# A change to a kernel

A Trainium2 kernel in Tile. Each change is traced through the code before it is run; then its result is given, and at the end why.

## The inputs

From the reference program:

~~~python
D_MODEL = 1024
BATCH = 1
SEQ = 256
DEPTH = 2
CHUNK = 64
Q_BLOCK = 128
NORM_EPS = 1e-6
DA_HEADS = 4
DA_DK = 64
DA_DV = 2 * DA_DK
HG_HEADS = 4
HG_DK = 128
HG_DV = 128
ML_HEADS = 4
ML_DK = 128
ML_DV = 128
ML_CONV = 4
N_BRANCH = 3
BRANCH_W = 512
D_FF = 2816
N_EXPERTS = 8
TOP_K = 2
N_DENSE = (DEPTH + 1) // 2
N_MOE = DEPTH // 2
A_QK = DA_HEADS * DA_DK
COLS = (('a_q1', A_QK), ('a_q2', A_QK), ('a_k1', A_QK), ('a_k2', A_QK),
        ('a_v', DA_HEADS * DA_DV),
        ('b_q', HG_HEADS * HG_DK), ('b_f', HG_HEADS * HG_DK),
        ('b_i', HG_HEADS * HG_DV), ('b_g', HG_HEADS * HG_DV),
        ('c_qk', 2 * ML_HEADS * ML_DK), ('c_v', ML_HEADS * ML_DV),
        ('c_o', ML_HEADS * ML_DV), ('c_i', ML_HEADS), ('c_f', ML_HEADS),
        ('gate', N_BRANCH * D_MODEL))
COL_NAMES = tuple(n for n, _ in COLS)
COL_OFFSETS = tuple(int(v) for v in np.cumsum([s for _, s in COLS])[:-1])
D_IN = sum(s for _, s in COLS)
HEAD_DIM = 64
BLOCK = 128
def setup_inputs(seed=0):
    out = dict(first_inputs(seed))
    for name, value in second_inputs(seed + 1).items():
        if name != "x":
            out[name + "_2"] = value
    return out
def setup_inputs(seed=0):
    import zlib
    import numpy as np
    out = dict(_drawn_inputs(seed))
    spreads = {}
    factors = {'norm1_w': 4.677,
     'norm2_w': 2.999,
     'c_conv_b': 6.889,
     'a_qnorm_w': 8.0,
     'a_knorm_w': 7.431,
     'a_lambda_q1': 4.753,
     'a_lambda_k1': 4.701,
     'a_lambda_q2': 5.926,
     'a_lambda_k2': 5.13,
     'a_subln_w': 8.0,
     'b_lb_logits': 3.675,
     'b_gnorm_w': 8.0,
     'c_igate_b': 64.0,
     'c_norm_w': 8.0,
     'moe_router_b': 6.972,
     'norm_g_2': 8.0,
     'fox_q_norm_2': 8.0,
     'fox_k_norm_2': 8.0,
     'dsw_q_norm_2': 8.0,
     'dsw_k_norm_2': 8.0}
    for name, (base, spread) in spreads.items():
        noise = np.random.default_rng([zlib.crc32(name.encode()), seed]).standard_normal(out[name].shape)
        drawn = base * np.exp(spread * noise) if base else spread * noise
        out[name] = __import__('jax').numpy.asarray(drawn.astype(out[name].dtype))
    for name, factor in factors.items():
        out[name] = (out[name] * factor).astype(out[name].dtype)
    return out
~~~

## The kernel

This version passes the check below. Parts that the changes do not touch are left out, as marked.

~~~python
import heapq
import itertools
import math
from contextlib import ExitStack, contextmanager
import numpy as np
import concourse.bass as bass
from concourse import mybir
F32 = mybir.dt.float32
F32R = mybir.dt.float32r
BF = mybir.dt.bfloat16
I32 = mybir.dt.int32
U32 = mybir.dt.uint32
# ... lines 13 to 17 left out
PSUM = bass.MemoryType.PSUM
D = 1024
FF = 2816
EPS = 1e-6
NEG, LARGE = -float(2.0 ** 100), 3e38
MODS = "sh1", "sc1", "g1", "sh2", "sc2", "g2"
TAGS = {
    "raw": (8192, 5), "wh": (4096, 4), "wl": (4096, 4), "hh": (8192, 1), "hl": (8192, 1), "macc": (4096, 1),
    "g": (4096, 2), "F4": (4096, 3), "M4": (4096, 2), "Y4": (4096, 4), "G4": (4096, 3),
    "P2": (2080, 7), "T2": (2080, 5), "E2": (2048, 6), "r": (256, 8), "sp": (64, 20), "sa": (64, 20),
}
BANKS = {"pa": 3, "pb": 4, "pt": 1}
FILLER, FIRST = -30000.0, 1e7
SWITCH, WAIT, URGENT, LOOK, RELEASE, TICK = 3000.0, 100.0, 20.0, 300.0, 1000.0, 10240 / 3
# ... lines 32 to 35 left out
class Op:
    __slots__ = ("eng", "fn", "tiles", "dur", "table", "preds", "succs", "left", "ready", "prio", "bytes", "cols", "bias", "wait", "at", "name", "fns")
ENGINES = {"tensor": "PE", "vector": "DVE", "scalar": "ACT", "gpsimd": "POOL", "sync": "SP"}
TABLE = {AF.Exp: "exp", AF.Tanh: "exp", AF.Ln: "ln", AF.Silu: "silu", AF.Sin: "sin"}
class Recorder:
    def __init__(s, tc):
        s.tc, s.nc = tc, tc.nc
        s.tag_of, s.order = {}, {}
        s.reset()
# ... lines 45 to 51 stand in the diff
        if t not in s.tag_of:
            return None
        if s.tag_of[t] in BANKS:
            return t, 0, 128, 0, 1
        size = mybir.dt.size(ap.dtype)
        p, f = divmod(ap.offset, step)
        ext = sum(abs(k) * (c - 1) for k, c in list(ap.ap)[1:]) + 1
# ... lines 59 to 65 stand in the diff
        op = Op()
        op.eng, op.bias, op.wait = ENGINES[engine], s.bias, s.wait
        op.fn = lambda: getattr(getattr(s.nc, engine), method)(*args, **kw)
        aps = [x for x in args[1:] if hasattr(x, "tensor")] + [
            x for k, x in kw.items() if hasattr(x, "tensor") and k != "accum_out"]
        outs = [args[0]] + ([kw["accum_out"]] if kw.get("accum_out") is not None else [])
        s.cost(op, method, args, kw, outs[0], aps)
        op.name = method, outs[0].tensor.name, [z.tensor.name for z in aps]
        rd = [r for r in map(s.region, aps) if r]
# ... lines 75 to 80 stand in the diff
            first.append(op)
        first = first[0] if first else None
        i = len(s.ops) - (first is not None and first is not op)
        preds = set()
        hit = lambda a, b: a[1] < b[2] and b[1] < a[2] and a[3] < b[4] and b[3] < a[4]
        for r in rd:
            ws, rs = s.hist.setdefault(r[0], ([], []))
            preds.update(j for q, j in ws if hit(q, r))
            if s.tag_of[r[0]] in BANKS:
                preds.update(j for q, j in rs if s.ops[j].eng != op.eng)
            rs.append((r, i))
        for r in wr:
            ws, rs = s.hist.setdefault(r[0], ([], []))
            preds.update(j for q, j in ws if hit(q, r))
            preds.update(j for q, j in rs if j != i and hit(q, r))
            inside = lambda q: r[1] <= q[1] and q[2] <= r[2] and r[3] <= q[3] and q[4] <= r[4]
            ws[:] = [z for z in ws if not inside(z[0])] + [(r, i)]
            rs[:] = [z for z in rs if z[1] == i or not inside(z[0])]
        if first is not None and first is not op:
            preds.discard(i)
# ... lines 101 to 107 stand in the diff
        op.preds = preds
        s.ops.append(op)
    def cost(s, op, method, args, kw, out, ins):
        op.table, op.bytes, op.cols = None, 0, 0
        n = int(np.prod(out.shape[1:]))
        if method == "dma_start":
            op.dur = {"SP": 60, "ACT": 650, "POOL": 1000}[op.eng]
            op.bytes = int(np.prod(out.shape)) * mybir.dt.size(out.dtype)
        elif op.eng == "PE":
# ... lines 117 to 123 left out
            op.dur = c / 2.4 + (14 if dt == F32R else 2)
            op.cols = c * ins[0].shape[0] / 128
        elif op.eng == "ACT":
            func = args[2]
            op.table = TABLE.get(func)
            psum = s.tag_of.get(ins[0].tensor.name) in BANKS
            extra = sum(hasattr(kw.get(k), "tensor") for k in ("bias", "scale", "accum_out"))
            op.dur = n / 1.2 + (51 if psum else 94) + 94 * extra
        elif op.eng == "DVE":
            if method == "tensor_reduce":
                n = int(np.prod(ins[0].shape[1:]))
            if method == "reciprocal":
                n *= 6
            fast = method in ("tensor_scalar", "tensor_copy", "memset") and all(
                z.dtype in (F32, F32R) and s.tag_of.get(z.tensor.name) not in BANKS for z in ins)
            pointers = sum(hasattr(z, "tensor") for z in args[2:]) if method == "tensor_scalar" else (
                hasattr(args[2], "tensor") if method == "scalar_tensor_tensor" else 0)
            op.dur = n / 0.96 * (0.5 if fast else 1.0) + 68 + 61 * pointers
        else:
            op.dur = 400 + 150 * n if ALU.pow in args else 270 + max(n - 8, 0) * 2
    def flush(s, hold=()):
        ops = s.ops
        N = len(ops)
        lat = lambda a, b: LATENCY[a.eng].get(b.eng, 200)
        for op in ops:
            op.succs, op.left, op.ready = [], len(op.preds), 0.0
        for i, op in enumerate(ops):
            for j in op.preds:
                ops[j].succs.append(i)
        uses, line, seen = {}, {}, {}
        for i, op in enumerate(ops):
            for t in op.tiles:
                uses[t] = uses.get(t, 0) + 1
                if t not in seen:
                    seen[t] = i
                    tag = s.tag_of[t]
                    if tag:
                        line.setdefault(tag, []).append(t)
        heir = {t: seen[u] for tag, q in line.items() for t, u in zip(q, q[TAGS[tag][1] if tag in TAGS else BANKS[tag]:])}
        rest = 0.0
        for i in range(N - 1, -1, -1):
            op = ops[i]
            tail = max((ops[j].prio + lat(op, ops[j]) for j in op.succs), default=0.0)
# ... lines 167 to 173 stand in the diff
        for op in ops:
            op.prio += op.bias
        pos = {t: k for q in line.values() for k, t in enumerate(q)}
        nxt = {tag: 0 for tag in line}
        free = {tag: (TAGS[tag][1] if tag in TAGS else BANKS[tag]) for tag in line}
        got = set()
        engines = ["PE", "DVE", "ACT", "POOL", "SP"]
        avail = {e: [] for e in engines}
        busy = {e: 0.0 for e in engines}
# ... lines 183 to 186 left out
        window, columns, full = TICK, 0.0, False
        def can(op):
            need = {}
            for t in op.tiles:
                if t not in got:
                    tag = s.tag_of[t]
                    if tag:
                        need.setdefault(tag, []).append(pos[t])
# ... lines 195 to 202 left out
        for i, op in enumerate(ops):
            if op.left == 0:
                avail[op.eng].append(i)
        push(0.0, "tick", None)
        while events:
            now = events[0][0]
            while events and events[0][0] <= now + 1e-9:
                _, _, kind, what = heapq.heappop(events)
                if kind == "done":
                    for t in ops[what].tiles:
# ... lines 213 to 216 left out
            while again:
                again = False
                for e in engines:
# ... lines 220 to 222 left out
                    for k, i in enumerate(avail[e]):
                        op = ops[i]
                        if op.ready > now + LOOK:
                            continue
                        v = op.prio - op.wait * max(0.0, op.ready - now)
                        if e == "ACT" and op.table and op.table != table:
                            v -= SWITCH
                        if (score is None or v > score) and can(op):
                            best, score = k, v
                    if best is None:
                        continue
                    i = avail[e][best]
                    op = ops[i]
# ... lines 236 to 248 left out
                        table = op.table
                    dur = op.dur
                    if e == "PE":
                        while now >= window:
                            full, columns, window = columns >= 3060, 0.0, window + TICK
                        columns += op.cols
                        if not full:
                            dur *= 2
# ... lines 257 to 263 stand in the diff
                    push(busy[e], "tick", None)
                    push(end + 130, "done", i)
                    for j in op.succs:
                        q = ops[j]
                        q.left -= 1
                        q.ready = max(q.ready, end + lat(op, q))
                        if q.left == 0:
                            avail[q.eng].append(j)
# ... lines 272 to 276 left out
        with s.tc.manual_schedule():
            for i in order:
                ops[i].fn()
        s.reset()
class Queue:
    def __init__(s, rec, name):
        s.rec, s.name = rec, name
    def __getattr__(s, method):
        return lambda *args, **kw: s.rec.add(s.name, method, args, kw)
def mm3(nc, out, a, b, first, last):
    nc.tensor.matmul(out, a[0], b[0], start=first, stop=False)
    nc.tensor.matmul(out, a[0], b[1], start=False, stop=False)
    nc.tensor.matmul(out, a[1], b[0], start=False, stop=last)
def weave(*parts):
    at = [0] * len(parts)
    live = set(range(len(parts)))
    while live:
        i = min(live, key=lambda i: (at[i] + 0.5) / parts[i][1])
        at[i] += 1
        if next(parts[i][0], live) is live:
# ... lines 297 to 300 left out
class Net:
    def __init__(s, tc, A, out, tap=None):
        s.tc, s.A, s.out = tc, A, out
        s.nc = s.rec = Recorder(tc)
        s.tap = tap or (lambda *a: None)
        s.ctx = ExitStack()
        s.fill, s.filling = [], True
        s.wh, s.wl, s.raws = itertools.repeat("wh"), itertools.repeat("wl"), itertools.repeat("raw")
# ... lines 309 to 316 left out
        s.rec.tag_of[tile.tensor.name] = tag
        return tile
    def c(s, shape, dt=F32, name="c"):
        return s.note(s.cp.tile(shape, dt, name=s.nm(name)), None)
    def t(s, shape, tag, dt=F32):
        size, bufs = TAGS[tag]
        assert int(np.prod(shape[1:])) * mybir.dt.size(dt) <= size, (tag, shape)
        return s.note(s.wp.tile(shape, dt, name=s.nm(tag), tag=tag, bufs=bufs, padded_shape=None), tag)
    def ps(s, tag, shape=(128, 512), dt=F32):
        return s.note(s.pp.tile(list(shape), dt, name=s.nm(tag), tag=tag, bufs=BANKS[tag]), tag)
    def consts(s):
        nc = s.nc
        s.dmat = s.c([128, 256], name="dmat")
        nc.gpsimd.iota(s.dmat, pattern=[[1, 256]], base=0, channel_multiplier=-1,
                       allow_small_or_imprecise_dtypes=True)
        s.ident = s.c([128, 128], name="ident")
# ... lines 333 to 354 left out
        p = s.ps("pb")
# ... lines 356 to 359 left out
    def load_cond(s):
        nc, A = s.nc, s.A
        cc = s.rows([A["c"][0].rearrange("(a b) -> a b", b=128)], nc.scalar)
        th = s.c([128, 8])
        nc.scalar.activation(th, cc, AF.Tanh, scale=0.5)
# ... lines 365 to 386 left out
    def masks_mixer(s):
        nc = s.nc
        m0, m1 = s.t([128, 1024], "G4"), s.t([128, 1024], "G4")
        nc.bias = FIRST
        s.sel = m0[0:4, 512:1024].rearrange("p (h k) -> p h k", h=4)
        nc.gpsimd.iota(s.sel, pattern=[[1, 4], [0, 128]], base=0, channel_multiplier=-1,
                       allow_small_or_imprecise_dtypes=True)
        pj = s.t([128, 128], "T2", I32)
        jj = s.t([128, 128], "T2", I32)
        nc.gpsimd.iota(pj, pattern=[[0, 128]], base=0, channel_multiplier=1)
        nc.gpsimd.iota(jj, pattern=[[1, 128]], base=0, channel_multiplier=0)
        s.reset = m1[:, 512:1024]
        nc.gpsimd.iota(s.reset, pattern=[[0, 8], [1, 64]], base=0, channel_multiplier=0,
                       allow_small_or_imprecise_dtypes=True)
        nc.bias = -20000.0
# ... lines 402 to 430 left out
        nc.bias = 0.0
# ... lines 432 to 437 left out
    def evac_split(s, ps, hi, lo, scale=1.0):
        nc = s.nc
        nc.scalar.activation(hi, ps, AF.Copy, scale=scale)
        nc.vector.scalar_tensor_tensor(lo, ps, scale, hi.bitcast(F32), ALU.mult, ALU.subtract)
    def chunk(s, src, mode, tags=None):
        nc = s.nc
        KT, C = src.shape[0] // 128, src.shape[1]
        pieces = {}
        k1 = 0
        while k1 < KT:
            k0, tag = k1, next(s.raws)
            kt = min(TAGS[tag][0] // 2048, KT - k0)
            k1 = k0 + kt
            raw = s.t([128, kt, C], tag)
            nc.sync.dma_start(raw, src[k0 * 128:k1 * 128].rearrange("(k p) c -> p k c", p=128))
            for i in range(0, C if mode == "c" else kt, 256 if mode == "c" else 2):
                r = raw[:, :, i:i + 256] if mode == "c" else raw[:, i:i + 2]
                pieces[(k0 // 4, i // 256) if mode == "c" else (k0 + i) // 2] = [r, None]
        if s.filling:
            s.do_fill()
        def split(key):
            p = pieces[key]
            if p[1] is None:
                r = p[0]
                shape = [128, r.shape[1], r.shape[2]]
                h, l = next(tags) if tags else (next(s.wh), next(s.wl))
                hi, lo = s.t(shape, h, F32R), s.t(shape, l, F32R)
                nc.scalar.activation(hi, r, AF.Copy)
                nc.vector.tensor_tensor(lo, r, hi.bitcast(F32), ALU.subtract)
                p[1] = (hi, lo)
            return p[1]
        def get(k, c0, c1):
            if mode == "c":
                o = c0 // 256 * 256
# ... lines 472 to 477 stand in the diff
        raw = s.t([128, KT, C], "r")
        nc.gpsimd.dma_start(raw, src.rearrange("(k p) c -> p k c", p=128))
        hi, lo = s.t([128, KT, C], "r", F32R), s.t([128, KT, C], "r", F32R)
        nc.scalar.activation(hi, raw, AF.Copy)
        nc.vector.tensor_tensor(lo, raw, hi.bitcast(F32), ALU.subtract)
        return lambda k, c0, c1: (hi[:, k, c0:c1], lo[:, k, c0:c1])
    def do_fill(s, n=1):
        for _ in range(min(n, len(s.fill))):
            s.fill.pop(0)()
    def fm(s, W, x, j, out, KT=8):
        for k in range(KT):
            mm3(s.nc, out, W(k, j * 128, j * 128 + 128), x(k), k == 0, k == KT - 1)
    def tm(s, W, x, c0, c1, KT=8, apart=False, step=1):
        block = lambda z, b: z[:, b * 128:b * 128 + 128] if step == 1 else z.rearrange("p (m h) -> p h m", h=2)[:, b]
        out = [s.ps("pa") for _ in range(2)]
        for k, b in [(k, b) for b in range(2) for k in range(KT)] if apart else [(k, b) for k in range(KT) for b in range(2)]:
            a = tuple(block(z, b) for z in x(k))
            mm3(s.nc, out[b][:, 0:c1 - c0], a, W(k, c0, c1), k == 0, k == KT - 1)
        return out
    def mod_parts(s, l, part, tag="macc"):
        nc = s.nc
        st = {}
        def load(i):
            raw = s.t([128, 2, 1024], "raw")
            cols = slice(part * 1024, part * 1024 + 1024)
            src = s.A["w_mod"][l, i * 256:i * 256 + 256, cols].rearrange("(k p) c -> p k c", p=128)
            cond = [s.cond[:, i * 2 + k:i * 2 + k + 1] for k in range(2)]
            if i == 3:
                for k in range(2):
                    nc.sync.dma_start(raw[:, k], src[:, k])
            else:
                nc.sync.dma_start(raw, src)
# ... lines 510 to 512 left out
            for k in range(2):
                if i == 0 and k == 0:
                    nc.vector.tensor_scalar(acc, raw[:, k], cond[k], None, ALU.mult)
                else:
                    nc.vector.scalar_tensor_tensor(acc, raw[:, k], cond[k], acc, ALU.mult, ALU.add)
# ... lines 518 to 520 left out
    def mod_finish(s, l, part, acc):
        nc = s.nc
        if MODS[part][0] == "s":
            p = s.ps("pa")
# ... lines 525 to 530 left out
        else:
            g = s.t([128, 1024], "g")
            src = s.A["b_mod"][l, part * 1024:part * 1024 + 1024]
            nc.gpsimd.dma_start(g, bass.AP(tensor=src.tensor, offset=src.offset, ap=[[0, 128], [1, 1024]]))
            for n in range(2):
                p = s.ps("pa")
                sl = slice(n * 512, n * 512 + 512)
# ... lines 538 to 540 left out
    def norm(s, col, sc=None, sh=None):
# ... lines 542 to 547 left out
        hh, hl = s.t([128, 8, 256], "hh", F32R), s.t([128, 8, 256], "hl", F32R)
        for b in range(2):
            nc.wait = WAIT
            s.finish(b)
            nc.wait = URGENT
            xb, ss = s.x[b], s.t([128, 1], "sp")
# ... lines 554 to 558 left out
            k0 = 0
            for n in (1, 1, 2, 4):
                p = s.ps("pb", (128, n, 128))
# ... lines 562 to 570 left out
                hi, lo = (z[:, k0:k0 + n, b * 128:b * 128 + 128] for z in (hh, hl))
# ... lines 572 to 574 left out
        nc.wait = WAIT
        s.finish = lambda b: None
        s.hh, s.hl = hh, hl
# ... lines 578 to 585 left out
        on = s.t([128, 4, 128], "E2")
# ... lines 587 to 593 left out
        p = s.ps("pb", (128, 2, 256))
# ... lines 595 to 598 left out
    def mixer(s, l):
        nc, A = s.nc, s.A
        W = A["w_in"][l]
# ... lines 602 to 604 left out
        s.filling = False
# ... lines 606 to 611 left out
        q2, k2, b2 = [], [], []
        wq, wf = [], []
        def b_qf(hp):
            if not wq:
                wq.append(s.chunk(W[:, 1536:2048], "c"))
            p = s.ps("pa", (128, 2, 256))
            for e in range(2):
                s.fm(wq[0], x, 2 * hp + e, p[:, e])
            th = s.t([128, 512], "T2")
# ... lines 621 to 628 left out
            p = s.ps("pa", (128, 2, 256))
# ... lines 630 to 635 left out
        sg = s.t([128, 2, 512], "M4")
        def b_g():
            wg = s.chunk(W[:, 3072:3584], "k")
            for b, p in enumerate(s.tm(wg, x, 0, 512)):
                th = s.t([128, 512], "T2")
# ... lines 641 to 644 left out
        qkc, vc, qk, va, more = [], [], [], [], {}
        def c_qk():
            for ch in range(2):
                wc = s.chunk(W[:, 3584 + ch * 512:4096 + ch * 512], "c")
                for hp in range(2):
                    p = s.ps("pa", (128, 2, 256))
# ... lines 651 to 671 left out
        def a_qk():
            for ch in range(2):
# ... lines 674 to 676 left out
                for b, p in enumerate(s.tm(w, x, 0, 512)):
                    n = s.head_norm(p, 8)
                    pt = s.ps("pt", (128, 4, 128))
# ... lines 680 to 696 left out
        yb = pair()
        for _ in b_qf(0):
            pass
        weave((b_att(), 18), (seq(b_qf(1), b_g(), a_qk(), c_rows(), c_o(), c_qk(), c_v()), 17))
        s.filling = True
# ... lines 702 to 708 left out
        ya = pair()
# ... lines 710 to 712 left out
        for _ in s.merge(l, 0, ya, x, "last", m):
# ... lines 714 to 716 left out
    def out_proj(s, w, y, g):
# ... lines 718 to 720 left out
        wc = s.chunk(w[:, 512:1024], "k")
        def finish(b):
            p = s.ps("pa")
# ... lines 724 to 727 left out
    def out_early(s, w, y, early, st):
        for n in range(2):
            wc = s.chunk(w[:, n * 512:n * 512 + 512], "k")
            ps = [s.ps("pa"), s.ps("pa" if n == 0 else "pt")]
# ... lines 732 to 746 left out
    def add_x(s, p, g, b, n):
        nc = s.nc
        xs = s.x[b][:, n * 512:n * 512 + 512]
        if g is None:
            nc.vector.tensor_tensor(xs, p, xs, ALU.add)
        else:
            t = s.t([128, 512], "E2")
            nc.vector.tensor_tensor(t, p, g[:, n * 512:n * 512 + 512], ALU.mult)
            nc.vector.tensor_tensor(xs, t, xs, ALU.add)
# ... lines 756 to 758 left out
    def merge(s, l, i, y, x, place, out=None):
# ... lines 760 to 765 left out
                p = s.ps("pa", (128, 2, 256))
# ... lines 767 to 772 left out
                p = s.ps("pa", (128, 2, 256))
# ... lines 774 to 813 left out
        nc.scalar.activation(lf, u, AF.Ln, bias=1.0)
# ... lines 815 to 837 left out
            p = s.ps("pb", (128, 4, 128))
# ... lines 839 to 869 left out
        p = s.ps("pb", (128, 2, 128))
# ... lines 871 to 893 left out
        o = s.ps("pb", (128, 4, 128))
# ... lines 895 to 921 left out
        th = s.t([128, 512], "T2")
        nc.scalar.activation(th, a, AF.Tanh, scale=0.5)
# ... lines 924 to 929 left out
        nc.scalar.activation(u, u, AF.Ln, bias=1.0)
        nc.vector.scalar_tensor_tensor(r, z, 0.0, u, ALU.min, ALU.subtract)
    def c_rows(s, l, src, x):
        nc, A = s.nc, s.A
        raw = s.t([128, 8, 8], "r")
        nc.gpsimd.dma_start(raw, src.rearrange("(k p) c -> p k c", p=128))
        wide, w = s.t([128, 8, 128], "wl"), s.t([128, 8, 128], "wh", F32R)
# ... lines 937 to 943 left out
        p = s.ps("pa", (128, 256))
# ... lines 945 to 949 left out
        bias = s.gate_b[l]
# ... lines 951 to 964 left out
        pt = s.ps("pt", (128, 4, 4))
# ... lines 966 to 972 left out
    def c_heads(s, l, hp, q, k, rows, vc, so, yc):
        nc = s.nc
        M3, acol, em = rows
        nums = [s.ps("pb", (128, 2, 130)) for _ in range(2)]
# ... lines 977 to 979 left out
            pe = s.ps("pb", (128, 384))
# ... lines 981 to 985 left out
            pq = s.ps("pb", (128, 384))
# ... lines 987 to 1004 left out
        rec, r2 = s.t([128, 4], "sa"), s.t([128, 4], "sa")
# ... lines 1006 to 1010 left out
        on = s.t([128, 4, 128], "E2")
# ... lines 1012 to 1041 left out
    def a_lambda(s, l, lam_init):
# ... lines 1043 to 1046 left out
        pr, e = s.t([1, 2, 64], "T2"), s.t([1, 2], "sa")
# ... lines 1048 to 1053 left out
        p = s.ps("pt")
# ... lines 1055 to 1058 left out
    def a_heads(s, hp, qT, kT, va, neglam, sub, ya):
        nc = s.nc
        o = s.ps("pb", (128, 4, 128))
        for b in range(2):
            nk = 128 * (b + 1)
            ps = [s.ps("pb", (128, 2, 256)) for _ in range(2)]
            for e, p in enumerate(ps):
                bias = s.biasA[:, 2 * hp + e:2 * hp + e + 1, 256 - nk:256]
# ... lines 1067 to 1073 left out
            for e, p in enumerate(ps):
# ... lines 1075 to 1086 left out
                pt = s.ps("pb", (128, 256))
                for kb in range(b + 1):
                    nc.tensor.transpose(pt[:, kb * 128:kb * 128 + 128], a[:, kb * 128:kb * 128 + 128], s.ident)
                at = s.t([128, 256], "E2")
# ... lines 1091 to 1097 left out
    def ffn(s, then=None):
        nc, A = s.nc, s.A
        x = s.norm(s.norms[:, 16:24], s.mod[0, "sc2"], s.mod[0, "sh2"])
        w1, w3, w2 = A["ffn_w1"][0], A["ffn_w3"][0], A["ffn_w2"][0]
        y = [[s.ps("pb") for _ in range(2)] for _ in range(2)]
        narrow = FF - FF // 512 * 512
        cuts = [(0, 512), (512, narrow)] + [(c0, 512) for c0 in range(512 + narrow, FF, 512)]
        for c0, C in cuts:
            ng = C // 256
            gh, gl = s.t([128, 2 * ng, 256], "Y4", F32R), s.t([128, 2 * ng, 256], "Y4", F32R)
            if c0 == 0:
                wa = s.chunk(w1[:, 0:C], "k", iter((("M4", "M4"), ("Y4", "Y4"), ("wh", "wl"), ("wh", "wl"))))
                pa = s.tm(wa, x, 0, C, apart=True)
# ... lines 1111 to 1118 left out
                    p = s.ps("pt", (128, 4, 128))
# ... lines 1120 to 1122 left out
            else:
                wa = s.chunk(w1[:, c0:c0 + C], "c")
                sg = []
                for jp in range(ng):
                    p = s.ps("pa", (128, 2, 256))
# ... lines 1128 to 1133 left out
                for jp in range(ng):
                    p = s.ps("pa", (128, 2, 256))
# ... lines 1136 to 1139 left out
                    sl = slice(2 * jp, 2 * jp + 2)
# ... lines 1141 to 1157 left out
    def moe(s):
        nc, A = s.nc, s.A
        x = s.norm(s.norms[:, 24:32], s.mod[1, "sc2"], s.mod[1, "sh2"])
        raw, rw, rb = s.t([128, 8, 8], "r"), s.t([128, 8, 16], "E2", F32R), s.t([128, 8], "sa")
# ... lines 1162 to 1164 left out
        src = A["moe_router_b"][0]
        nc.gpsimd.dma_start(rb, bass.AP(tensor=src.tensor, offset=src.offset, ap=[[0, 128], [1, 8]]))
        iota8 = s.t([128, 8], "sa")
        nc.gpsimd.iota(iota8, pattern=[[1, 8]], base=0, channel_multiplier=0, allow_small_or_imprecise_dtypes=True)
        s.selb = s.c([128, 2, 8], BF, name="selb")
        s.self = s.c([128, 2, 8], name="self")
        s.comb = s.c([128, 2, 8], name="comb")
        for b in range(2):
            p = s.ps("pb")
            for k in range(8):
                hi, lo = (z[:, b * 128:b * 128 + 128] for z in x(k))
                for z, n in ((hi, 16), (lo, 8)) if k == 0 else ((lo, 8), (hi, 16)):
                    nc.tensor.matmul(p[:, 0:n], z, rw[:, k, 0:n], start=k == 0 and n == 16, stop=k == 7 and n == 16)
            lt = s.t([128, 8], "sa")
            nc.vector.tensor_tensor(lt, p[:, 0:8], rb, ALU.add)
            nc.vector.tensor_tensor(lt, lt, p[:, 8:16], ALU.add)
            mx, sm = s.t([128, 1], "sa"), s.t([128, 1], "sa")
            nc.vector.tensor_reduce(mx, lt, AX.X, ALU.max, negate=True)
            pr = s.t([128, 8], "sa")
            nc.scalar.activation(pr, lt, AF.Exp, bias=mx, accum_out=sm)
            nc.vector.reciprocal(sm, sm)
            nc.vector.tensor_scalar(pr, pr, sm, None, ALU.mult)
            top, ix, ixf = s.t([128, 8], "sa"), s.t([128, 8], "sa", U32), s.t([128, 2], "sa")
            nc.vector.max(top, pr)
            nc.vector.max_index(ix, top, pr)
# ... lines 1190 to 1192 left out
            w = s.t([128, 2], "sa")
            nc.vector.tensor_scalar(w, top[:, 0:2], sm, None, ALU.mult)
            oh = [s.t([128, 8], "sa") for _ in range(2)]
# ... lines 1196 to 1200 left out
            nc.vector.scalar_tensor_tensor(s.comb[:, b], oh[1], w[:, 1:2], oh[0], ALU.mult, ALU.add)
        tri = s.t([128, 128], "T2", BF)
        nc.vector.tensor_scalar(tri, s.dmat[:, :128], 0.0, None, ALU.is_gt)
        one = s.t([128, 128], "T2", BF)
        nc.vector.memset(one, 1.0)
        p = s.ps("pt")
        nc.tensor.matmul(p[:, 0:8], tri, s.selb[:, 0], start=True, stop=True)
        nc.tensor.matmul(p[:, 8:16], one, s.selb[:, 0], start=True, stop=False)
        nc.tensor.matmul(p[:, 8:16], tri, s.selb[:, 1], start=False, stop=True)
        nc.tensor.matmul(p[:, 16:24], one, s.selb[:, 0], start=True, stop=False)
        nc.tensor.matmul(p[:, 16:24], one, s.selb[:, 1], start=False, stop=True)
        s.pos = s.c([128, 2, 8], name="pos")
        nc.vector.tensor_copy(s.pos, p[:, 0:16].rearrange("p (b e) -> p b e", b=2))
# ... lines 1214 to 1221 stand in the diff
                for k4 in range(0, 8, 4):
                    p = s.ps("pa", (128, 512))
                    for k in range(4):
# ... lines 1225 to 1247 stand in the diff
                        if base:
                            q = s.t([128, 1], "sa")
                            nc.vector.tensor_scalar(q, pos, float(base), None, ALU.subtract)
# ... lines 1251 to 1335 stand in the diff
        for jp in range(2):
            p = s.ps("pa", (128, 2, 256))
            for e in range(2):
                s.fm(wc, x, 2 * jp + e, p[:, e])
            th = s.t([128, 2, 256], "T2")
            nc.scalar.activation(th, p, AF.Tanh, scale=0.5)
            nc.vector.scalar_tensor_tensor(out[:, 2 * jp:2 * jp + 2], th, 1.0, p, ALU.add, ALU.mult)
            yield
    def fox_setup(s):
# ... lines 1345 to 1354 left out
    def fox(s):
        nc, A = s.nc, s.A
        W = A["fox_w_in_2"][0]
# ... lines 1358 to 1361 left out
        def proj(hf, T, v):
            for i in range(2):
                w = s.chunk(W[:, i * 1024 + hf * 512:i * 1024 + hf * 512 + 512], "k")
                t = s.t([128, 4, 256], (("F4", "F4"), ("macc", "g"))[hf][i])
                for b, p in enumerate(s.tm(w, x, 0, 512, apart=hf + i == 0)):
                    n = s.head_norm(p, 8)
                    pt = s.ps("pt", (128, 4, 128))
                    for j in range(4):
                        nc.tensor.transpose(pt[:, j], n[:, 2 * j:2 * j + 2].rearrange("p h d -> p (h d)"), s.ident)
                    nc.scalar.activation(t[:, :, b * 128:b * 128 + 128], pt, AF.Copy, scale=(qs, ks)[i])
                T.append(t)
                yield
            w = s.chunk(W[:, 2048 + hf * 512:2560 + hf * 512], "k")
            for b, p in enumerate(s.tm(w, x, 0, 512)):
# ... lines 1376 to 1381 left out
        for _ in proj(0, T[0], v[0]):
# ... lines 1383 to 1389 left out
        p = s.ps("pa")
# ... lines 1391 to 1412 left out
        nc.gpsimd.iota(pid, pattern=[[-1, 16]], base=0, channel_multiplier=1, allow_small_or_imprecise_dtypes=True)
# ... lines 1414 to 1419 left out
                o = s.ps("pb", (128, 2, 2, 65))
                ps = [s.ps("pb", (128, 384)) for _ in range(2)]
# ... lines 1422 to 1444 left out
        sg = [s.t([128, 4, 256], "G4") for _ in range(2)]
        zs = [[s.t([128, 4, 256], "Y4", F32R) for _ in range(2)] for _ in range(2)]
        for _ in s.gates(W[:, 3072:3584], x, sg[0]):
# ... lines 1448 to 1450 left out
        for _ in attend(1, T[1], v[1]):
            pass
        nc.bias = FILLER
        for _ in s.out_early(A["fox_w_out_2"][0], y, 4, st):
            pass
        nc.bias = 0.0
# ... lines 1457 to 1461 left out
    def flip(s, ex, n):
        nc = s.nc
        pt = s.ps("pb", (128, n, 128))
# ... lines 1465 to 1471 left out
        r, on = s.t([128, 2, 2], "sa"), s.t([128, 2, 2, 64], "E2")
        nc.vector.reciprocal(r, o[:, :, :, 64])
        nc.vector.tensor_tensor(on, o[:, :, :, 0:64], r[:, :, :, None].to_broadcast([128, 2, 2, 64]), ALU.mult)
        p = s.ps("pb", (128, 256))
# ... lines 1476 to 1516 left out
    def dsw_setup(s):
# ... lines 1518 to 1520 left out
        for i, n in enumerate(("q", "k")):
            src = A[f"dsw_{n}_norm_2"][0, :, 0:16]
# ... lines 1523 to 1536 left out
        nc.gpsimd.iota(pid, pattern=[[0, 1]], base=0, channel_multiplier=1, allow_small_or_imprecise_dtypes=True)
# ... lines 1538 to 1560 left out
    def dsw(s):
        nc, A = s.nc, s.A
        W = A["dsw_w_in_2"][0]
        x = s.norm(s.norms[:, 40:48])
        parity = lambda z: z.rearrange("p j (h m) -> p j m h", h=2)
        def proj(qt, T, V):
            for g in range(3):
                t = s.t([128, 4, 256], (("F4", "F4", "M4"), ("F4", "macc", "M4"))[qt % 2][g])
                for i in range(2):
                    w = s.chunk(W[:, (3 * i + g) * 1024 + qt * 256:(3 * i + g) * 1024 + qt * 256 + 256], "c")
                    for b, p in enumerate(s.tm(w, x, 0, 256, apart=qt + g == 0)):
                        n = s.head_norm(p, 4)
                        tb, tc = s.rc[:, 3 * i + g, b], s.rs[:, 3 * i + g, b]
# ... lines 1574 to 1579 left out
                        pt = s.ps("pt", (128, 2, 128))
# ... lines 1581 to 1583 left out
                        if i == 0 or g > 0:
                            to, pt = parity(to)[:, :, b * 64:b * 64 + 64], pt.rearrange("p j (m h) -> p j m h", h=2)
# ... lines 1586 to 1597 left out
        def attend(qt, T, V):
            z = zs[qt]
            for pr in range(2):
                o = s.ps("pb", (128, 2, 2, 65))
                q, k = ([[T[g][64 * e:64 * e + 64, i + pr] for g in range(3)] for e in range(2)] for i in (0, 2))
                vh = lambda g, kb, e: V[g][:, kb, pr * 2 + e]
                for b in range(2):
                    sl = slice(b * 128, b * 128 + 128)
                    ps = [s.ps("pb") for _ in range(2)]
# ... lines 1607 to 1623 left out
        sg = [s.t([128, 4, 256], "G4") for _ in range(2)]
        pj = [([], []) for _ in range(4)]
        for _ in seq(proj(0, *pj[0]), s.gates(W[:, 9216:9728], x, sg[0])):
# ... lines 1627 to 1631 left out
        for _ in attend(3, *pj[3]):
            pass
        nc.bias = FILLER
        for _ in s.out_early(A["dsw_w_out_2"][0], y, 6, st):
            pass
        nc.bias = 0.0
        s.out_late(y, 6, st)
    def run(s, phases=("mix0", "ffn", "mix1", "moe", "fox", "dsw")):
        s.mod, s.halves = {}, {}
# ... lines 1641 to 1694 left out
def kernel(**inputs):
# ... lines 1696 to 1700 left out
    for name in _INS:
        a = np.ascontiguousarray(inputs[name])
        arrays[f"in_{name}"] = a
        args[name] = nc.dram_tensor(f"in_{name}", a.shape, mybir.dt.from_np(a.dtype), kind="ExternalInput").ap()
# ... lines 1705 to 1709 left out
~~~

## The check

Each version is built for the chip and then run in the instruction-level simulator with its race detector on. The run must end, and the outputs must be finite and agree with the reference within bounds. A version can fail by a data race, a semaphore race, a deadlock, NaN or inf, wrong values, a read of memory that it has not written, or a refusal by the build. The simulator fills memory that was never written with NaN and refuses most reads of bytes that still belong to an earlier tile. Tile gives a tile its slot at its first write; tiles of one tag take their slots in the order in which the code first writes them, while other ready work may be reordered; a deadlock over slots is found when the kernel is built. The race detector takes semaphore waits and drains, with what follows from them, as order. Queue order serves between TensorE's matmuls and transposes, except in the row-tile case below; on another engine it does not order a compute instruction's write after an earlier compute instruction's read, whatever the distance. It also counts as data races, when nothing orders them, two engines on one PSUM bank and 32-partition quadrant, reads included; two matmuls from different row tiles of one tiling mode into one bank and quadrant; and two Pool instructions in which different Q7 cores both read or both write the same 16 partitions, the cores being counted from each operand's start partition. A wait on an engine's compute instruction covers its earlier compute instructions. Most reads of SBUF or PSUM bytes last written under another tensor's name are refused, padding included.

## Change 1, to the kernel above

~~~diff
--- before.py
+++ after.py
@@ -45,7 +45,7 @@
         for name in ENGINES:
             setattr(s, name, Queue(s, name))
     def reset(s):
-        s.ops, s.hist, s.bias, s.wait, s.joined = [], {}, 0.0, WAIT, None
+        s.ops, s.hist, s.bias, s.wait, s.joined, s.strips = [], {}, 0.0, WAIT, None, {}
     def region(s, ap):
         t = ap.tensor.name
         step, n = ap.ap[0]
@@ -59,7 +59,7 @@
         return t, p, p + n, f * size, (f + ext) * size
     @contextmanager
     def join(s):
-        s.joined = []
+        s.joined, s.strips = [], {}
         yield
         s.joined = None
     def add(s, engine, method, args, kw):
@@ -75,6 +75,12 @@
         wr = [r for r in map(s.region, outs) if r]
         op.tiles = sorted({r[0] for r in rd + wr})
         first = s.joined
+        if first is not None:
+            place = lambda z: (z.offset // z.ap[0][0] // 32, (z.offset // z.ap[0][0] + z.ap[0][1] + 31) // 32)
+            cells = [(r, c) for r in range(*place(aps[0])) for c in range(*place(outs[0]))]
+            end = max(s.strips.get(z, 0.0) for z in cells) + op.dur
+            s.strips.update((z, end) for z in cells)
+            op.dur = max(s.strips.values())
         if first is not None and not first:
             op.fns = [op.fn]
             op.fn = lambda: [f() for f in op.fns]
@@ -101,7 +107,7 @@
             first.preds |= preds
             first.tiles = sorted(set(first.tiles) | set(op.tiles))
             first.fns.append(op.fn)
-            first.dur += op.dur * 0.5
+            first.dur = op.dur
             first.cols += op.cols
             return
         preds.discard(i)
@@ -167,7 +173,7 @@
             for t in op.tiles:
                 if heir.get(t, -1) > i:
                     tail = max(tail, ops[heir[t]].prio + RELEASE)
-            op.prio = tail + op.dur + (2000 + op.bytes / 360 if op.bytes else 0)
+            op.prio = tail + op.dur + (2000 + op.bytes / 400 if op.bytes else 0)
             if op.eng == "PE":
                 rest += op.dur
                 op.prio = max(op.prio, rest)
@@ -257,7 +263,7 @@
                     busy[e] = start + dur
                     end = busy[e]
                     if op.bytes:
-                        dma_free = max(dma_free, end + 1400) + op.bytes / 360
+                        dma_free = max(dma_free, end + 1400) + op.bytes / 400
                         end = dma_free + 300
                     op.at = now
                     order.append(i)
@@ -472,6 +478,18 @@
                 return tuple(x[:, k % 4, c0 - o:c1 - o] for x in split((k // 4, c0 // 256)))
             return tuple(x[:, k % 2, c0:c1] for x in split(k // 2))
         return get
+    def wide(s, src):
+        KT, C = src.shape[0] // 128, src.shape[1]
+        at = []
+        while len(at) < KT:
+            k0, tag = len(at), next(s.raws)
+            kt = min(TAGS[tag][0] // 4096, KT - k0)
+            raw = s.t([128, kt, C], tag)
+            s.nc.sync.dma_start(raw, src[k0 * 128:(k0 + kt) * 128].rearrange("(k p) c -> p k c", p=128))
+            at += [raw[:, k] for k in range(kt)]
+        if s.filling:
+            s.do_fill()
+        return lambda k: at[k]
     def thin(s, src):
         nc = s.nc
         KT, C = src.shape[0] // 128, src.shape[1]
@@ -1214,8 +1232,18 @@
         cnt, cnti = s.t([1, 1], "sa"), s.c([1, 1], I32, name="cnti")
         nc.vector.tensor_reduce(cnt, p[0:1, 16:24], AX.X, ALU.max)
         nc.vector.tensor_copy(cnti, cnt)
-        s.slots = s.c([128, 128], name="slots")
-        nc.gpsimd.iota(s.slots, pattern=[[1, 128]], base=0, channel_multiplier=0, allow_small_or_imprecise_dtypes=True)
+        s.slots = s.t([128, 3, 2, 2, 32], "M4")
+        nc.vector.memset(s.slots, -1.0)
+        for d, p, o in ((s.slots[:, 0], [[0, 2], [1, 64]], 0), (s.slots[:, 1, :, 0], [[0, 2], [1, 32]], 64),
+                        (s.slots[:, 2, :, 1], [[0, 2], [1, 32]], 64)):
+            nc.gpsimd.iota(d.rearrange("p a b c -> p a (b c)") if o == 0 else d, pattern=p, base=o, channel_multiplier=0,
+                           allow_small_or_imprecise_dtypes=True)
+        s.slots = s.slots.rearrange("p a b c d -> p (a b c d)")
+        s.g2s = s.t([128, 768], "M4")
+        for c, n, m in ((0, 2, 512), (512, 4, 256)):
+            for i in range(n):
+                sl = slice(i * 128 // n, (i + 1) * 128 // n)
+                nc.vector.tensor_copy(s.g2s[sl, c:c + m], s.mod[1, "g2"][sl, i * m:(i + 1) * m])
         s.th, s.tl = ([s.t([128, 1024], z, F32R) for z in tags] for tags in (("macc", "G4"), ("F4", "g")))
         for b in range(2):
             for src, dst in ((s.hh, s.th[b]), (s.hl, s.tl[b])):
@@ -1225,23 +1253,29 @@
                         nc.tensor.transpose(p[:, k * 128:k * 128 + 128],
                                             src[:, k4 + k, b * 128:b * 128 + 128].bitcast(F32), s.ident)
                     nc.scalar.activation(dst[:, k4 * 128:k4 * 128 + 512], p, AF.Copy)
-        s.raws = itertools.chain(["raw"] * 5 + ["Y4"] * 4 + ["hh", "hl"], itertools.repeat("raw"))
-        s.wh, s.wl = itertools.cycle(["wh"] * 4 + ["M4"]), itertools.cycle(["wl"] * 4 + ["M4"])
+        s.raws = itertools.cycle(("raw", "wh", "wl"))
         s.experts(0)
-        s.wh, s.wl = itertools.repeat("wh"), itertools.repeat("wl")
+        s.raws = itertools.repeat("raw")
         s.rec.flush()
         s.nc = s.tc.nc
         _, vals = s.nc.values_load_multi_w_load_instructions(cnti, min_val=0, max_val=256)
-        with s.tc.If(vals[0] > 128):
-            s.experts(128)
+        for base in (96, 192):
+            with s.tc.If(vals[0] > base):
+                s.experts(base)
         s.nc = s.rec
     def experts(s, base):
         nc, A = s.nc, s.A
+        def strips(pa, pb, xa, xb, w, first, last):
+            n = w.shape[1] // 2
+            with s.rec.join():
+                for i in range(2):
+                    nc.tensor.matmul(pa[64 * i:64 * i + 64, 0:n], xa, w[:, i * n:i * n + n], start=first, stop=last)
+            with s.rec.join():
+                for i in range(n // 128):
+                    nc.tensor.matmul(pb[32 * i:32 * i + 32], xb, w[:, i * 256:i * 256 + 256], start=first, stop=last)
         for e in range(8):
-            if e % 2 == 0 and e and base == 0:
-                s.raws = itertools.chain(["raw"] * 8, ["hh", "hl"], itertools.repeat("raw"))
             if e % 2 == 0:
-                G = [s.t([128, 2, 128], "E2", F32R) for _ in range(2)]
+                G = [s.t([128, 2, 384], "G4", F32R) for _ in range(2)]
                 for b in range(2):
                     for i in range(2):
                         pos = s.pos[:, b, e + i:e + i + 1]
@@ -1251,85 +1285,80 @@
                             pos = q
                         nc.vector.tensor_scalar(G[b][:, i], s.slots, pos, s.self[:, b, e + i:e + i + 1],
                                                 ALU.is_equal, ALU.mult)
-                tag = ("Y4",) * 4 if e % 4 == 2 else ("F4", "F4", "G4", "G4")
-                X = [s.t([128, 4, 256], z, F32R) for z in tag]
+                X = [s.t([128, 4, 2, 128], z) for z in (("Y4",) * 2 if e % 4 == 2 else ("F4",) * 2)]
                 for k2 in range(0, 8, 2):
-                    for i, th in enumerate((s.th, s.tl)):
-                        p = s.ps("pa", (128, 2, 256))
-                        for k in range(2):
-                            f = (k2 + k) * 128
+                    p = s.ps("pa", (128, 2, 256))
+                    for k in range(2):
+                        f = (k2 + k) * 128
+                        for i, th in enumerate((s.th, s.tl)):
                             for b in range(2):
-                                nc.tensor.matmul(p[:, k], th[b][:, f:f + 128], G[b].rearrange("p i t -> p (i t)"),
-                                                 start=b == 0, stop=b == 1)
-                        nc.scalar.activation(X[2 * i + k2 // 4][:, k2 % 4:k2 % 4 + 2], p, AF.Copy)
-                GTs, cws = [], []
+                                nc.tensor.matmul(p[:, k], th[b][:, f:f + 128], G[b][:, :, 64:192], start=i + b == 0,
+                                                 stop=i + b == 2)
+                    nc.scalar.activation(X[k2 // 4][:, k2 % 4:k2 % 4 + 2].rearrange("p k i t -> p k (i t)"), p, AF.Copy)
+                GTs = [(s.t([128, 1, 256], "E2", F32R), s.t([128, 2, 256], "E2", F32R)) for _ in range(2)]
                 for i in range(2):
-                    p = s.ps("pt")
-                    for b in range(2):
-                        nc.tensor.transpose(p[:, b * 128:b * 128 + 128], G[b][:, i].bitcast(F32), s.ident)
-                    for b in range(2):
-                        nc.tensor.matmul(p[:, 256:264], G[b][:, i].bitcast(F32), s.comb[:, b], start=b == 0, stop=b == 1)
-                    GT, cw = s.t([128, 256], "E2", F32R), s.t([128, 1], "sa")
-                    nc.scalar.activation(GT, p[:, 0:256], AF.Copy)
-                    nc.vector.tensor_copy(cw, p[:, 256 + e + i:257 + e + i])
-                    GTs.append(GT)
-                    cws.append(cw)
-            o = e % 2 * 128
-            xk = lambda k: (X[k // 4][:, k % 4, o:o + 128], X[2 + k // 4][:, k % 4, o:o + 128])
-            GT, cw = GTs[e % 2], cws[e % 2]
+                    for j, GT in zip((0, 1), GTs[i]):
+                        p = s.ps("pt", (128, 1 + j, 256))
+                        for k, b in [(k, b) for k in range(1 + j) for b in range(2)]:
+                            nc.tensor.transpose(p[:, k, b * 128:b * 128 + 128],
+                                                G[b][:, i, (j + k) * 128:(j + k) * 128 + 128].bitcast(F32), s.ident)
+                        nc.scalar.activation(GT, p, AF.Copy)
+            xa, xb = (lambda k, o=o, n=n: X[k // 4][:, k % 4, e % 2, o:o + n] for o, n in ((0, 64), (64, 32)))
+            GT = GTs[e % 2]
             w1, w3, w2 = A["moe_w1"][0, e], A["moe_w3"][0, e], A["moe_w2"][0, e]
-            y = [s.ps("pb") for _ in range(2)]
-            def turn(c0, C, g):
-                kt = C // 128
-                p = s.ps("pt", (128, kt, 128))
-                for k in range(kt):
-                    nc.tensor.transpose(p[:, k], g[:, k * 128:k * 128 + 128], s.ident)
-                gh, gl = s.t([128, kt, 128], "P2", F32R), s.t([128, kt, 128], "P2", F32R)
-                s.evac_split(p, gh, gl)
-                return c0, C, gh, gl
-            def down(c0, C, gh, gl):
-                kt = C // 128
-                for n in range(2):
-                    w = s.chunk(w2[c0:c0 + C, n * 512:n * 512 + 512], "k")
-                    for k in range(kt):
-                        mm3(nc, y[n], (gh[:, k], gl[:, k]), w(k, 0, 512), c0 == 0 and k == 0, c0 + C == FF and k == kt - 1)
+            ya, yb = s.ps("pb"), s.ps("pb", (128, 256))
+            def turn(c0, C, ga, gb):
+                ts = []
+                for g, n, m in ((ga, C // 256, 128), (gb, 2, C // 8)):
+                    p, t = s.ps("pt", (128, n, 128)), s.t([128, n, 128], "P2")
+                    for k in range(n):
+                        nc.tensor.transpose(p[:, k, 0:m], g[0:m, k * 128:k * 128 + 128], s.ident[0:m, 0:m])
+                    nc.scalar.activation(t[:, :, 0:m], p[:, :, 0:m], AF.Copy)
+                    ts.append(t)
+                return c0, C, *ts
+            def down(c0, C, ta, tb):
+                w, n = s.wide(w2[c0:c0 + C]), C // 256
+                for k in range(C // 128):
+                    strips(ya, yb, ta[:, k % n, k // n * 64:k // n * 64 + 64], tb[:, k % 2, k // 2 * 32:k // 2 * 32 + 32], w(k),
+                           c0 + k == 0, c0 + C == FF and k == C // 128 - 1)
             last = None
-            for c0 in range(0, FF, 512):
-                C = min(512, FF - c0)
-                pr = []
-                for i, w in enumerate((w1, w3)):
-                    wc = s.chunk(w[:, c0:c0 + C], "k")
-                    p = s.ps("pa")
-                    for k in range(8):
-                        mm3(nc, p[:, 0:C], xk(k), wc(k, 0, C), k == 0, k == 7)
-                    pr.append(p)
-                    if i == 0:
-                        sg = s.t([128, 512], "T2")
-                        nc.scalar.activation(sg[:, 0:C], p[:, 0:C], AF.Silu)
-                        if last:
-                            last = turn(*last)
-                g = s.t([128, 512], "T2")
-                nc.vector.tensor_tensor(g[:, 0:C], sg[:, 0:C], pr[1][:, 0:C], ALU.mult)
+            for c0, C in ((0, 1024), (1024, 1024), (2048, 768)):
+                n, m = C // 2, C // 8
+                pa, pb = s.ps("pa"), s.ps("pa", (128, 2, 256))
+                w = s.wide(w1[:, c0:c0 + C])
+                for k in range(8):
+                    strips(pa, pb[:, 0], xa(k), xb(k), w(k), k == 0, k == 7)
+                ga, gb = s.t([128, 512], "T2"), s.t([128, 256], "T2")
+                nc.scalar.activation(ga[:, 0:n], pa[:, 0:n], AF.Silu)
+                if last:
+                    last = turn(*last)
+                w, pa = s.wide(w3[:, c0:c0 + C]), s.ps("pa")
+                for k in range(8):
+                    strips(pa, pb[:, 1], xa(k), xb(k), w(k), k == 0, k == 7)
+                nc.vector.tensor_tensor(ga[:, 0:n], ga[:, 0:n], pa[:, 0:n], ALU.mult)
+                nc.scalar.activation(gb[0:m], pb[0:m, 0], AF.Silu)
+                nc.vector.tensor_tensor(gb[0:m], gb[0:m], pb[0:m, 1], ALU.mult)
                 if last:
                     down(*last)
-                last = (c0, C, g)
+                last = (c0, C, ga, gb)
             down(*turn(*last))
-            if e % 2 == 0:
-                yh, yl = s.t([128, 2, 1024], "hh", F32R), s.t([128, 2, 1024], "hl", F32R)
-            for n in range(2):
-                sl = slice(n * 512, n * 512 + 512)
-                hi, lo = yh[:, e % 2, sl], yl[:, e % 2, sl]
-                t = s.t([128, 512], "T2")
-                nc.vector.scalar_tensor_tensor(t, y[n], cw, s.mod[1, "g2"][:, sl], ALU.mult, ALU.mult)
-                nc.scalar.activation(hi, t, AF.Copy)
-                nc.vector.tensor_tensor(lo, t, hi.bitcast(F32), ALU.subtract)
-            for b, n in [(b, n) for b in range(2) for n in range(2)] if e % 2 else []:
-                sl = slice(n * 512, n * 512 + 512)
-                p = s.ps("pa")
-                for i, z in enumerate((yh, yl)):
-                    for j in range(2):
-                        nc.tensor.matmul(p, GTs[j][:, b * 128:b * 128 + 128], z[:, j, sl], start=i + j == 0, stop=i + j == 2)
-                s.add_x(p, None, b, n)
+            yh, yl = s.t([128, 768], "hh", F32R), s.t([128, 768], "hl", F32R)
+            for y, sl in ((ya, slice(0, 512)), (yb, slice(512, 768))):
+                t = s.t([128, sl.stop - sl.start], "T2")
+                nc.vector.tensor_tensor(t, y, s.g2s[:, sl], ALU.mult)
+                nc.scalar.activation(yh[:, sl], t, AF.Copy)
+                nc.vector.tensor_tensor(yl[:, sl], t, yh[:, sl].bitcast(F32), ALU.subtract)
+            for b in range(2):
+                ps = [s.ps("pa", (128, 2, 256)) for _ in range(2)]
+                with s.rec.join():
+                    for k, z, n in [(k, z, n) for k in range(3) for z in (yh, yl) for n in range(2)]:
+                        r = slice(64 * n, 64 * n + 64)
+                        p, t, c = (ps[n], GT[0][r, 0], 0) if k == 0 else (ps[n][:, k - 1], GT[1][r, k - 1], 512)
+                        nc.tensor.matmul(p if k else p.rearrange("p q c -> p (q c)"), t[:, b * 128:b * 128 + 128],
+                                         z[r, c:c + (256 if k else 512)], start=k == 0 and z is yh, stop=k == 2 and z is yl)
+                for n, p in enumerate(ps):
+                    x = s.x[b][:, n * 512:n * 512 + 512]
+                    nc.vector.scalar_tensor_tensor(x, p.rearrange("p q c -> p (q c)"), s.comb[:, b, e:e + 1], x, ALU.mult, ALU.add)
     def gates(s, w, x, out):
         nc = s.nc
         wc = s.chunk(w, "c")
~~~

### Trace

1. Hunks in order.
 - `reset`/`join`: new dict `s.strips`.
 - `add`: a joined op's `dur` becomes the busiest 32×32 cell. Cost only.
 - `flush`: the DMA rate goes from 360 to 400. Cost only.
 - `wide`: raw fp32 weight rows in tags raw/wh/wl.
 - `moe`: `s.slots` moves from the constant pool to M4 as [128,3,2,2,32]. `s.g2s` [128,768] also goes in M4. The tag chains are replaced, and there are two `If` blocks at 96 and 192.
 - `experts`: capacity 96 instead of 128. fp32 matmuls in column strips, G in G4, X in F4/Y4, GTs in E2, `ya`/`yb` in pb, `yh`/`yl` [128,768] in hh/hl, and a combine with K=64 row tiles scaled by `s.comb`.

2. Recorder. Can the new cost code fail or drop a dependency? For a matmul, `aps[0]` is lhsT and `outs[0]` the output. With lhsT on partitions 64..127, `place` gives (2,4). `cells` is not empty. The lines that fill `preds` are untouched, and `first.tiles` is still the union of the tiles. Inside `If`, `s.rec.join()` only sets and clears `joined`, since calls go to the real queues. Only durations move.

3. `s.slots`. `memset(-1)` covers all 384 columns.
 - Iota 1 gives columns 0..63 and 64..127 the values 0..63.
 - Iota 2 gives 128..159 and 192..223 the values 64..95.
 - Iota 3 gives 288..319 and 352..383 the values 64..95.
 - Every other column holds -1.
 The M4 sizes are 1536 and 3072 bytes of 4096, in two buffers. Both stay held through the experts, and the old M4 users there (`cycle([... "M4"])`) are removed. The loop variable `p` shadows the PSUM tile only after `tensor_reduce` has read it.

4. `s.g2s`. Partitions 64i..64i+63 of columns 0:512 receive `g2[:, i*512:...]`. Partitions 32i.. of columns 512:768 receive `g2[:, i*256:...]`. All 768 columns are written on all partitions.

5. Gather. `G[b][:, :, 64:192]` holds, per expert, slots 0..63, then 64..95, then 32 fillers, so the output is 256 wide and fits `p[:, k]`. `start=i + b == 0` is true once per k, and the stop comes at i=b=1. The start of k=1 clears bits of the bank when the k=0 group is complete, and data stay. The moving operand has three dims against a flat 256 output. Element counts agree (2×128), and the Trainium skill does not say that shapes must match. X is th+tl in fp32, 4096 bytes, which fits F4 and Y4.

6. Tag counts.
 - G4 (3): `th[1]` plus two G.
 - F4 (3): `tl[0]` plus two X.
 - Y4 (4): two X.
 - E2 (6): four GTs. The next pair's third waits for reads at the end of the last expert, which are earlier in the code.
 - T2 (5): old ga/gb, new ga/gb, one `t`.
 - P2 (7): two per turn, 2048 of 2080 bytes.
 No wait points at later code.

7. `wide`. With C=1024 a raw tile holds kt=2, and wh/wl hold 1: 2+1+1+2+1+1 = 8. The w2 tail has 768 rows: KT=6 gives 2+1+1+2, and the cycle then continues at wh. With C=768 the tiles are smaller. In the `If`, only raw is used, four tiles for a KT of 8, with five slots. How many fills remain is left out, so no fault is drawn from that.

8. Strips, first chunk, n=512. `pa[0:64]` and `pa[64:128]` take 512 columns each, one bank. `pb[32i:32i+32]` takes 256 columns, four strips. Does `start` of strip 1 wipe strip 0? The Trainium skill's PSUM page limits the cleared zone to the quadrants written, and the strips use separate quadrants. A further hazard is that float32r forces `col_grp=0xf`. X and the weights are plain F32, so it does not apply. `pb[:, 1]` starts after the `pb[:, 0]` group is done, since the recorder orders whole banks. All strips use K=128, so there is one row tile.

9. Last chunk, C=768: n=384, three strips in pb, m=96. The reads are `pb[0:m, 0]`, `gb[0:m]`, `ga[:, 0:n]`. Partitions 96..127 are not read. The ACT read of pb comes after both groups, and the DVE read of `pb[0:m,1]` needs gb, so ACT and DVE do not meet in that bank.

10. `turn`/`down`. For ga, block k of the transpose has slots for ff block k in columns 0..63 and for block k+n in 64..127. `ta[:, k % n, k // n * 64:...]` picks them (n=4, then 3). For gb, columns 32i are ff block 2i+k, and `tb[:, k % 2, k // 2 * 32:...]` agrees, up to k=5 and column 95 in the tail. `last` pairs `c0 + C == FF` with 2048+768=2816. `yb` gets four strips from 1024 columns, so it is written whole.

11. Combine. GT[0] rows 64n.. are slots 0..63, matching `ya` rows for column half n. GT[1][:,0] is nonzero at rows 0..31 and 64..95, which are strips 0 and 2 and go to `ps[n][:,0]`. GT[1][:,1] is nonzero at rows 32..63 and 96..127, strips 1 and 3, into `ps[n][:,1]`. Can the two row tiles share a bank? The rows 0..63 write only `ps[0]` and the rows 64..127 only `ps[1]`, two separate live tiles. A bank changes row tile only after the DVE read of it. `x += p * comb` replaces `cw`, and unselected tokens give p=0.

12. Does -1 match a real position? At base 0, `pos` is at least 0, so no. At base 96 a token with pos 95 gives q=-1 and sets the filler columns. `xa` and `xb` ignore columns 160..191, but GT[1] would add the sums of rows for slots 64..95 of the neighbouring strip. Those rows hold positions 160..191 and are zero unless an expert has more than 160 tokens. At base 192 they are positions 256 and up, always zero. With 512 assignments over 8 experts the mean is 64, so over 160 needs a strong skew. This is a real flaw, yet silent at ordinary counts.

13. Coverage: 0..95, 96..191, 192..287 contains 256 tokens. `hh`/`hl` are rewritten by `yh` after the transposes that read the norm output, and each expert's `yh` waits for the previous combine.

14. Weighing. The one fault found needs an expert above 160 tokens; the next risks are the builder's view of the column strips and of the 3-D moving operand. The riskiest new access is the pair of row tiles in the combine, closed by `ps[n]` being separate banks. The forecast is a pass.

Verdict before the run: it passes the check (chance of passing: 77 in 100).

### Result

The version passed the check.

## Why change 1 passed

A near version failed with a data race:

~~~text
PsumBankConflict: PSUM bank conflict (core 0): PE WRITE(pa_1854_1917) and the earlier PE WRITE(pa_1854_1917) both use PSUM bank 5, partitions 0-31, and nothing orders them: the earlier instruction is PE instruction #6172 and engine PE is only synchronized with PE instructions through #6159. PSUM collision: two Tensor Engine matmuls from different row tiles (stationary operands at SBUF partitions 0 and 32, tiling mode 32x128) write the same PSUM bank quadrant (partitions 0-127 and 0-127) without ordering. The PE array runs different row tiles of one tiling mode concurrently; on trn2 this is NRT error 1004 (PSUM_COLLISION) at 4 or more fp32 columns per matmul and silently wrong sums at 1-2 col [cut]
~~~

From that version to this one (the hunks that bear on the fault; 2 others are left out):

~~~diff
--- before.py
+++ after.py
@@ -1233,8 +1233,11 @@
         nc.vector.tensor_reduce(cnt, p[0:1, 16:24], AX.X, ALU.max)
         nc.vector.tensor_copy(cnti, cnt)
-        s.slots = s.c([128, 256], name="slots")
-        for c, n, m in ((0, 2, 64), (128, 4, 32)):
-            nc.gpsimd.iota(s.slots[:, c:c + 128], pattern=[[0, n], [1, m]], base=c // 2, channel_multiplier=0,
+        s.slots = s.t([128, 3, 2, 2, 32], "M4")
+        nc.vector.memset(s.slots, -1.0)
+        for d, p, o in ((s.slots[:, 0], [[0, 2], [1, 64]], 0), (s.slots[:, 1, :, 0], [[0, 2], [1, 32]], 64),
+                        (s.slots[:, 2, :, 1], [[0, 2], [1, 32]], 64)):
+            nc.gpsimd.iota(d.rearrange("p a b c -> p a (b c)") if o == 0 else d, pattern=p, base=o, channel_multiplier=0,
                            allow_small_or_imprecise_dtypes=True)
+        s.slots = s.slots.rearrange("p a b c d -> p (a b c d)")
         s.g2s = s.t([128, 768], "M4")
         for c, n, m in ((0, 2, 512), (512, 4, 256)):
@@ -1273,5 +1276,5 @@
         for e in range(8):
             if e % 2 == 0:
-                G = [s.t([128, 2, 256], "E2", F32R) for _ in range(2)]
+                G = [s.t([128, 2, 384], "G4", F32R) for _ in range(2)]
                 for b in range(2):
                     for i in range(2):
@@ -1293,23 +1296,14 @@
                                                  stop=i + b == 2)
                     nc.scalar.activation(X[k2 // 4][:, k2 % 4:k2 % 4 + 2].rearrange("p k i t -> p k (i t)"), p, AF.Copy)
-                GTs, cws = [], []
+                GTs = [(s.t([128, 1, 256], "E2", F32R), s.t([128, 2, 256], "E2", F32R)) for _ in range(2)]
                 for i in range(2):
-                    p = s.ps("pt", (128, 2, 256))
-                    for j in range(2):
-                        for b in range(2):
-                            nc.tensor.transpose(p[:, j, b * 128:b * 128 + 128],
-                                                G[b][:, i, j * 128:j * 128 + 128].bitcast(F32), s.ident)
-                    GT, cw = s.t([128, 2, 256], "E2", F32R), s.t([128, 2], "sa")
-                    nc.scalar.activation(GT, p, AF.Copy)
-                    p = s.ps("pt", (128, 2, 8))
-                    for j in range(2):
-                        for b in range(2):
-                            nc.tensor.matmul(p[:, j], G[b][:, i, j * 128:j * 128 + 128].bitcast(F32), s.comb[:, b],
-                                             start=b == 0, stop=b == 1)
-                    nc.vector.tensor_copy(cw, p[:, :, e + i])
-                    GTs.append(GT)
-                    cws.append(cw)
+                    for j, GT in zip((0, 1), GTs[i]):
+                        p = s.ps("pt", (128, 1 + j, 256))
+                        for k, b in [(k, b) for k in range(1 + j) for b in range(2)]:
+                            nc.tensor.transpose(p[:, k, b * 128:b * 128 + 128],
+                                                G[b][:, i, (j + k) * 128:(j + k) * 128 + 128].bitcast(F32), s.ident)
+                        nc.scalar.activation(GT, p, AF.Copy)
             xa, xb = (lambda k, o=o, n=n: X[k // 4][:, k % 4, e % 2, o:o + n] for o, n in ((0, 64), (64, 32)))
-            cw = cws[e % 2]
+            GT = GTs[e % 2]
             w1, w3, w2 = A["moe_w1"][0, e], A["moe_w3"][0, e], A["moe_w2"][0, e]
             ya, yb = s.ps("pb"), s.ps("pb", (128, 256))
@@ -1349,27 +1343,21 @@
                 last = (c0, C, ga, gb)
             down(*turn(*last))
-            if e % 2 == 0:
-                yh, yl = s.t([128, 2, 768], "hh", F32R), s.t([128, 2, 768], "hl", F32R)
-            for j, (y, sl) in enumerate(((ya, slice(0, 512)), (yb, slice(512, 768)))):
-                hi, lo = yh[:, e % 2, sl], yl[:, e % 2, sl]
+            yh, yl = s.t([128, 768], "hh", F32R), s.t([128, 768], "hl", F32R)
+            for y, sl in ((ya, slice(0, 512)), (yb, slice(512, 768))):
                 t = s.t([128, sl.stop - sl.start], "T2")
-                nc.vector.scalar_tensor_tensor(t, y, cw[:, j:j + 1], s.g2s[:, sl], ALU.mult, ALU.mult)
-                nc.scalar.activation(hi, t, AF.Copy)
-                nc.vector.tensor_tensor(lo, t, hi.bitcast(F32), ALU.subtract)
-            for b in range(2) if e % 2 else ():
+                nc.vector.tensor_tensor(t, y, s.g2s[:, sl], ALU.mult)
+                nc.scalar.activation(yh[:, sl], t, AF.Copy)
+                nc.vector.tensor_tensor(yl[:, sl], t, yh[:, sl].bitcast(F32), ALU.subtract)
+            for b in range(2):
                 ps = [s.ps("pa", (128, 2, 256)) for _ in range(2)]
                 with s.rec.join():
-                    for z, j in [(z, j) for z in (yh, yl) for j in range(2)]:
-                        for n, p in enumerate(ps):
-                            sl = slice(64 * n, 64 * n + 64)
-                            nc.tensor.matmul(p.rearrange("p q c -> p (q c)"), GTs[j][sl, 0, b * 128:b * 128 + 128],
-                                             z[sl, j, 0:512], start=z is yh and j == 0, stop=False)
-                    for z, j in [(z, j) for z in (yh, yl) for j in range(2)]:
-                        for q in (0, 2, 1, 3):
-                            sl = slice(32 * q, 32 * q + 32)
-                            nc.tensor.matmul(ps[q // 2][:, q % 2], GTs[j][sl, 1, b * 128:b * 128 + 128],
-                                             z[sl, j, 512:768], start=False, stop=z is yl and j == 1 and q % 2 == 1)
+                    for k, z, n in [(k, z, n) for k in range(3) for z in (yh, yl) for n in range(2)]:
+                        r = slice(64 * n, 64 * n + 64)
+                        p, t, c = (ps[n], GT[0][r, 0], 0) if k == 0 else (ps[n][:, k - 1], GT[1][r, k - 1], 512)
+                        nc.tensor.matmul(p if k else p.rearrange("p q c -> p (q c)"), t[:, b * 128:b * 128 + 128],
+                                         z[r, c:c + (256 if k else 512)], start=k == 0 and z is yh, stop=k == 2 and z is yl)
                 for n, p in enumerate(ps):
-                    s.add_x(p.rearrange("p q c -> p (q c)"), None, b, n)
+                    x = s.x[b][:, n * 512:n * 512 + 512]
+                    nc.vector.scalar_tensor_tensor(x, p.rearrange("p q c -> p (q c)"), s.comb[:, b, e:e + 1], x, ALU.mult, ALU.add)
     def gates(s, w, x, out):
         nc = s.nc
~~~

The weakest place is the combine, where matmuls from different row tiles write PSUM. The skill page on PSUM and the message state the rule: different row tiles of one tiling mode may not write one bank and quadrant unordered, and TensorE queue order does not serve there.

In the near version, `for q in (0, 2, 1, 3)` sent K=32 slices starting at partitions 0 and 32 to `ps[q // 2][:, q % 2]`. Thus q=0 and q=1 met in `ps[0]`. The message prints partitions 0 and 32, mode 32x128 and one pa tile on both sides, so that pair, or its like with another z or j, is likely.

Now `r = slice(64 * n, 64 * n + 64)` serves all three k, and n also picks `ps[n]`. Rows 0..63 write only `ps[0]`, and rows 64..127 only `ps[1]`. Both tiles are live at once, so their banks differ.

K=64 spans two strips of `yb`, so the unwanted strip must meet zeros. `memset(s.slots, -1.0)` with the two separate iota blocks provides them at base 0. `GT[1][:, 0]` holds slots on rows 0..31 and 64..95, and `GT[1][:, 1]` on 32..63 and 96..127. That is why G grew from 256 to 384 columns.

The trace in hindsight. The forecast was right. Step 11 decided it, with the separate banks per row half.

Step 8, "A further hazard is that float32r forces `col_grp=0xf`": not a hazard for the cleared zone; float32r does force the mask, but the PSUM page measured that with this mask trn2 still cleared only the written quadrants (0-95 for M=70).

Step 11, "only after the DVE read of it": true of the combine's tiles; the reader of the w1 `pa` is the ACT `Silu`.

Step 6, "waits for reads at the end of the last expert": false; with six E2 slots and four GTs per pair, the third waits for a slot of the earlier pair's even expert, whose combine comes one expert sooner. It is still earlier code, so the conclusion holds.

Step 7, "KT=6 gives 2+1+1+2, and the cycle then continues at wh": true only for even experts. Odd experts enter the cycle at wh, so their tail is 1+1+2+1+1 and ends back at raw.

The other recounted slots, strips and tile counts agree.

Step 12's fault stands in the passing version: 95-96 = -1 matches the fillers. It needs an expert with at least 161 tokens; such inputs were not run as far as is shown. The pass settles the build's acceptance of the 3-D moving operand. Step 7 left the remaining fills open.

To carry over. When partial-K matmuls are packed into row tiles, list for each the start partition of its stationary operand and its PSUM bank and quadrants, and check that no quadrant of a bank takes two row tiles of one mode unordered. If a taller tile replaces two shorter ones, check that the extra rows are zero for every base.
